# A change to a kernel

A Trainium2 kernel in Tile for eight cores. Each change is traced through the code before it is run; then its result is given, and at the end why.

## The inputs

From the reference program:

~~~python
D_MODEL = 1024
BATCH = 1
SEQ = 1024
DEPTH = 1
CTX_LEN = 256
GRID_W = 64
EPS = 1e-6
SSD_EXPAND = 2
D_INNER = SSD_EXPAND * D_MODEL
HEAD_DIM = 64
N_HEADS = D_INNER // HEAD_DIM
N_GROUPS = 8
HEADS_PER_GROUP = N_HEADS // N_GROUPS
D_STATE = 128
D_CONV = 5
CHUNK = 128
DT_MIN = 1e-3
DT_MAX = 1e-1
GS = N_GROUPS * D_STATE
CONV_DIM = D_INNER + 2 * GS
FFT_WIDTH = D_MODEL
FFT_GROUPS = 8
FFT_GROUP_DIM = FFT_WIDTH // FFT_GROUPS
N_BRANCH = 2
DT_START = CONV_DIM
Z_START = DT_START + 2 * N_HEADS
FFT_START = Z_START + D_INNER
GATE_START = FFT_START + FFT_WIDTH
IN_WIDTH = GATE_START + N_BRANCH * D_MODEL
SSD_IN_WIDTH = Z_START
D_FF = 256 * ((8 * D_MODEL + 3 * 256 - 1) // (3 * 256))
kernel_name = 'hybrid_ssd_fourier_dit_block'
_first_inputs = setup_float32
_narrow_inputs = setup_float32
~~~

The reference program's inputs, by name, type and shape, before any split over the cores:

~~~text
x: bfloat16 [1, 1024, 1024]
c: bfloat16 [1, 1024]
ctx: bfloat16 [1, 256, 1024]
c_ctx: bfloat16 [1024]
w_ada: bfloat16 [1, 1024, 6144]
b_ada: bfloat16 [1, 6144]
norm1_g: bfloat16 [1, 1024]
w_in: bfloat16 [1, 1024, 9280]
conv_w: bfloat16 [1, 5, 4096]
conv_b: bfloat16 [1, 4096]
dt_bias: bfloat16 [1, 2, 32]
a_log: bfloat16 [1, 2, 32]
d_skip: bfloat16 [1, 32]
ssd_norm_g: bfloat16 [1, 2048]
w_ssd_out: bfloat16 [1, 2048, 1024]
w_fft_out: bfloat16 [1, 1024, 1024]
w_o: bfloat16 [1, 1024, 1024]
norm2_g: bfloat16 [1, 1024]
w_ffn_in: bfloat16 [1, 1024, 5632]
w_ffn_out: bfloat16 [1, 2816, 1024]
final_g: bfloat16 [1024]
~~~

## The kernel

This version passes the check below.

~~~python
import math
from contextlib import ExitStack
import ml_dtypes
import numpy as np
import concourse.bass as bass
from concourse import mybir
from concourse.libnrt import PhysicalAddress, get_dma_mask_from_physical, logical_to_physical_core_id
F32 = mybir.dt.float32
BF = mybir.dt.bfloat16
ACT = mybir.ActivationFunctionType
ALU = mybir.AluOpType
EPS = 1e-6
ALL8 = ("core_a", "core_b", "hbm")
GROUPS = [list(range(8))]
def input_shard_spec():
    return {
        "dt_bias": (None, None, ALL8),
        "a_log": (None, None, ALL8),
        "d_skip": (None, ALL8),
        "ssd_norm_g": (None, ALL8),
    }
def _constants():
    i = np.arange(128)
    eye = np.eye(128)
    uf = (i[:, None] > i[None, :]).astype(float)
    ub = (i[:, None] < i[None, :]).astype(float)
    vf = (i[:, None] <= i[None, :]).astype(float)
    vb = (i[:, None] >= i[None, :]).astype(float)
    ones = np.ones((128, 128))
    def dft(n):
        j = np.arange(n)
        return np.exp(-2j * np.pi * np.outer(j, j) / n) / math.sqrt(n)
    r = np.kron(dft(16), np.eye(8))
    c = dft(128)
    w = np.kron(np.eye(2), dft(64))
    negf, negb = -1e30 * (1 - vf), -1e30 * (1 - vb)
    cols = [eye, uf, ub, vf, vb, ones, r.real, r.imag, c.real, c.imag, -c.imag, c.real, w.real, -w.imag, negf, negb]
    return np.concatenate(cols, axis=1).astype(ml_dtypes.bfloat16)
def kernel(tc, ins, outs):
    nc = tc.nc
    V, S, G, PE, SY = nc.vector, nc.scalar, nc.gpsimd, nc.tensor, nc.sync
    pid = nc.partition_id()
    const_np = _constants()
    cdram = nc.inline_tensor(const_np, name="k_consts")
    KB = 1024
    def dep(later, earlier, sync=True):
        cls = mybir.DependencyClass.Sync if sync else mybir.DependencyClass.NoSync
        tc.add_manual_dep(later.ins, earlier.ins.name, mybir.DependencyInfo(cls, mybir.DependencyReason.DATA), reason="order")
    with ExitStack() as st:
        P = st.enter_context(tc.sbuf_pool(name="persist", bufs=1))
        A = st.enter_context(tc.sbuf_pool(name="arena", bufs=1))
        pm = st.enter_context(tc.psum_pool(name="pm", bufs=2))
        pf = st.enter_context(tc.psum_pool(name="pf", bufs=2))
        pt = st.enter_context(tc.psum_pool(name="pt", bufs=2))
        py = st.enter_context(tc.psum_pool(name="py", bufs=2))
        def mm(name):
            return pm.tile([128, 512], F32, tag="mm", name=name)
        def fil(name):
            return pf.tile([128, 512], F32, tag="fil", name=name)
        def yb(name):
            return py.tile([128, 512], F32, tag="y", name=name)
        def tp(name, shape=(128, 1024), dt=BF):
            return pt.tile(list(shape), dt, tag="tp", name=name)
        def at(shape, dt, name, off, bufs=1):
            return A.tile(list(shape), dt, name=name, offset=off, bufs=bufs)
        crow = P.tile([16, 128], BF, name="crow")
        nrow = P.tile([8, 128], BF, name="nrow")
        bada = P.tile([2, 256], BF, name="bada")
        SY.dma_start(out=crow[0:8, :], in_=ins["c"][0, :].rearrange("(k p) -> k p", p=128))
        S.dma_start(out=crow[8:16, :], in_=ins["c_ctx"][:].rearrange("(k p) -> k p", p=128))
        K = P.tile([128, const_np.shape[1]], BF, name="K")
        SY.dma_start(out=K[:, 0:128], in_=cdram[:, 0:128])
        wa1 = at([128, 8, 256], BF, "wa1", 52 * KB)
        SY.dma_start(out=wa1[:], in_=ins["w_ada"][0, :, bass.ds(pid * 256, 256)].rearrange("(k p) n -> p k n", p=128))
        S.dma_start(out=bada[:, 0:256], in_=ins["b_ada"][0, bass.ds(pid * 256, 256)].partition_broadcast(2))
        S.dma_start(out=nrow[:], in_=ins["norm1_g"][0, :].rearrange("(k p) -> k p", p=128))
        xt = at([128, 10, 1024], BF, "xt", 0)
        def xload(b):
            src = ins["x"][0, 256 * b : 256 * b + 256, :] if b < 4 else ins["ctx"][0]
            return SY.dma_start(out=xt[:, 2 * b : 2 * b + 2, :], in_=src.rearrange("(b p) d -> p b d", p=128))
        xload(0)
        xload(1)
        w1 = at([128, 8, 512], BF, "w1", 94 * KB)
        wz = at([128, 8, 256], BF, "wz", 118 * KB)
        wf = at([128, 8, 128], BF, "wf", 122 * KB)
        wdt_all = at([128, 8, 64], BF, "wdt_all", 60 * KB)
        wdt = at([128, 8, 8], BF, "wdt", 61 * KB)
        def win(dst, c0, n):
            return SY.dma_start(out=dst, in_=ins["w_in"][0, :, c0 if isinstance(c0, slice) else bass.ds(c0, n)]
                                .rearrange("(k p) n -> p k n", p=128))
        prow = P.tile([24, 128], BF, name="prow")
        cw = ins["conv_w"][0]
        cb = ins["conv_b"][0]
        G.dma_start(out=prow[0:5, :], in_=cw[:, bass.ds(pid * 256, 128)])
        G.dma_start(out=prow[5:10, :], in_=cw[:, bass.ds(pid * 256 + 128, 128)])
        G.dma_start(out=prow[10:15, :], in_=cw[:, bass.ds(pid * 128 + 2048, 128)])
        G.dma_start(out=prow[15:20, :], in_=cw[:, bass.ds(pid * 128 + 3072, 128)])
        G.dma_start(out=prow[20:22, :], in_=cb[bass.ds(pid * 256, 256)].rearrange("(b c) -> b c", b=2))
        G.dma_start(out=prow[22:23, :], in_=cb[bass.ds(pid * 128 + 2048, 128)].unsqueeze(0))
        G.dma_start(out=prow[23:24, :], in_=cb[bass.ds(pid * 128 + 3072, 128)].unsqueeze(0))
        dtb = P.tile([128, 8], BF, name="dtb")
        G.dma_start(out=dtb[:], in_=ins["dt_bias"][0].rearrange("d j -> (d j)").partition_broadcast(128))
        alog = P.tile([128, 8], BF, name="alog")
        G.dma_start(out=alog[:], in_=ins["a_log"][0].rearrange("d j -> (d j)").partition_broadcast(128))
        ident = K[:, 0:128]
        idf = P.tile([128, 128], F32, name="idf")
        V.tensor_copy(idf[:], ident)
        epst = P.tile([128, 1], F32, name="epst")
        V.memset(epst[:], EPS)
        mhalf = P.tile([128, 10], F32, name="mhalf")
        V.memset(mhalf[:], -0.5)
        scr = P.tile([16, 128], BF, name="scr")
        S.activation(scr[:], crow[:], ACT.Silu)
        psc = tp("psc", (128, 24))
        PE.transpose(psc[:, 0:16], scr[:], ident[0:16, 0:16])
        scT = P.tile([128, 2, 8], BF, name="scT")
        V.tensor_copy(scT[:].rearrange("p v k -> p (v k)"), psc[:, 0:16])
        modT = P.tile([128, 16, 2], F32, name="modT")
        def modulation(wa, n, c0, rows, blk0, ps, late):
            mrow = P.tile([2, n], F32, name=f"mrow{c0}")
            for k in range(8):
                PE.matmul(ps[0:2, 0:n], scT[:, :, k], wa[:, k, :], start=k == 0, stop=k == 7)
            last = V.tensor_tensor(mrow[:], ps[0:2, 0:n], bada[:, c0 : c0 + n], ALU.add)
            with tc.collective(replica_groups=GROUPS, shared_outs=[rows[:]], sems=1) as cc:
                inc = cc.remote_dma_broadcast_einops(rows[:], mrow[:], remote_sem=cc.sems[0], repeat="R p f -> S p R f")
                cc.wait_inc(cc.sems[0], inc, acquire=[rows[:]])
            rv = rows[:].rearrange("v r (b p) -> v (r b) p", p=128)
            nb = n // 16
            pmod = (fil if late else tp)("pmod")
            pmod = pmod[:, 0 : 2 * nb].rearrange("p (b v) -> p b v", v=2) if late else pmod[:].bitcast(F32)[:, 0 : 2 * nb].rearrange("p (b v) -> p b v", v=2)
            for b in range(nb):
                PE.transpose(pmod[:, b, :], rv[:, b, :], idf[0:2, 0:2])
            V.tensor_copy(modT[:, blk0 : blk0 + nb, :], pmod)
            return last
        rows1 = at([2, 8, 256], F32, "rows1", 44 * KB)
        m1 = modulation(wa1, 256, 0, rows1, 0, mm("ada1"), False)
        pn1 = tp("pn1", (128, 8))
        PE.transpose(pn1[:], nrow[:], ident[0:8, 0:8])
        n1g = P.tile([128, 8], F32, name="n1g")
        V.tensor_copy(n1g[:], pn1[:])
        sc1 = P.tile([128, 8, 2], F32, name="sc1")
        V.scalar_tensor_tensor(sc1[:], modT[:, 8:16, :], 1.0, n1g[:].unsqueeze(2).to_broadcast([128, 8, 2]), ALU.add, ALU.mult)
        after_m1 = win(w1[:, :, 256:384], pid * 128 + 2048, 128)
        dep(after_m1, m1)
        wa2 = at([128, 8, 512], BF, "wa2", 36 * KB)
        seq = [after_m1, win(w1[:, :, 384:512], pid * 128 + 3072, 128), win(w1[:, :, 0:256], pid * 256, 256), xload(2), xload(3), xload(4),
               win(wdt_all[:], slice(4096, 4160), 64),
               SY.dma_start(out=K[:, 128:], in_=cdram[:, 128:]),
               SY.dma_start(out=wa2[:], in_=ins["w_ada"][0, :, bass.ds(pid * 512 + 2048, 512)].rearrange("(k p) n -> p k n", p=128))]
        for e0, e1 in zip(seq[:-1], seq[1:]):
            dep(e1, e0, sync=False)
        wg = [None] * 4
        for i in (2, 3, 0, 1):
            t = at([128, 8, 512], BF, f"wg{i}", (62 + 8 * i) * KB)
            dep(SY.dma_start(out=t[:], in_=ins["w_in"][0, :, 7232 + 512 * i : 7744 + 512 * i].rearrange("(k p) n -> p k n", p=128)), seq[-1], sync=False)
            wg[i] = t
        win(wz[:], pid * 256 + 4160, 256)
        win(wf[:], pid * 128 + 6208, 128)
        xown = P.tile([128, 1024], BF, name="xown")
        SY.dma_start(out=xown[:], in_=ins["x"][0, bass.ds(pid * 128, 128), :])
        fg = P.tile([128, 1024], BF, name="fg")
        SY.dma_start(out=fg[:], in_=ins["final_g"][:].partition_broadcast(128))
        UF, UB, VF, VB, ONES = (K[:, 128 * i : 128 * i + 128] for i in range(1, 6))
        R16, C1, C2 = K[:, 768:1024], K[:, 1024:1280], K[:, 1280:1536]
        WR, WN = K[:, 1536:1664], K[:, 1664:1792]
        NEG = (K[:, 1792:1920], K[:, 1920:2048])
        VD = (VF, VB)
        hT = at([128, 8, 1280], BF, "hT", 124 * KB)
        junk = at([128, 1024], BF, "junk", 56 * KB)
        junk2 = at([128, 1024], BF, "junk2", 58 * KB)
        ss = P.tile([128, 10], F32, name="ss")
        rstd = P.tile([128, 10], F32, name="rstd")
        upad = at([128, 4, 1288], BF, "upad", 102 * KB)
        SEG = ((0, 512, 2), (512, 512, 514), (1024, 256, 1030))
        for b in range(4):
            for z0, z1 in ((0, 2), (1026, 1030), (1286, 1288)):
                V.memset(upad[:, b, z0:z1], 0.0)
        pdt = fil("pdt")
        pows = []
        hev = []
        NORM = ((0, 4, 0, 0), (4, 4, 512, 0), (8, 2, 1024, 1))
        for gi, (b0, nb, t0, vec) in enumerate(NORM):
            for b in range(b0, b0 + nb):
                if b % 2:
                    st_ = S.activation(junk[:], xt[:, b, :], ACT.Square, accum_out=ss[:, b : b + 1])
                else:
                    st_ = V.tensor_tensor_reduce(junk2[:], xt[:, b, :], xt[:, b, :], 1.0, 0.0, ALU.mult, ALU.add, ss[:, b : b + 1])
                if b == 0:
                    dep(st_, m1, sync=False)
                if gi > 0:
                    dep(st_, hev[-8 + 2 + 2 * ((b - b0) // 2) + b % 2], sync=False)
            sl = slice(b0, b0 + nb)
            V.tensor_scalar(ss[:, sl], ss[:, sl], 1.0 / 1024, EPS, ALU.mult, ALU.add)
            pows.append(G.tensor_tensor(rstd[:, sl], ss[:, sl], mhalf[:, 0:nb], ALU.pow))
            for b in range(b0, b0 + nb):
                V.tensor_scalar(xt[:, b, :], xt[:, b, :], rstd[:, b : b + 1], None, ALU.mult)
            for k in range(8):
                ps = tp("xT", (128, 512))
                for b in range(nb):
                    PE.transpose(ps[:, 128 * b : 128 * b + 128], xt[:, b0 + b, 128 * k : 128 * k + 128], ident)
                o = hT[:, k, t0 : t0 + 128 * nb]
                if k % 2:
                    hev.append(S.activation(o, ps[:, 0 : 128 * nb], ACT.Identity, bias=modT[:, k, vec : vec + 1], scale=sc1[:, k, vec : vec + 1]))
                else:
                    hev.append(V.tensor_scalar(o, ps[:, 0 : 128 * nb], sc1[:, k, vec : vec + 1], modT[:, k, vec : vec + 1], ALU.mult, ALU.add))
        def project(gi):
            t0, n, u0 = SEG[gi]
            for b in (2, 3, 0, 1):
                ps = mm("u")
                for k in range(8):
                    PE.matmul(ps[:, 0:n], w1[:, k, 128 * b : 128 * b + 128], hT[:, k, t0 : t0 + n], start=k == 0, stop=k == 7)
                if b % 2 or gi:
                    S.copy(upad[:, b, u0 : u0 + n], ps[:, 0:n])
                else:
                    V.tensor_copy(upad[:, b, u0 : u0 + n], ps[:, 0:n])
        project(0)
        prow2 = P.tile([42, 128], BF, name="prow2")
        dsk = P.tile([2, 2], BF, name="dsk")
        for o, i in ((prow2[0:8, :], ins["norm2_g"][0, :].rearrange("(k p) -> k p", p=128)),
                     (prow2[8:10, :], ins["ssd_norm_g"][0, :].rearrange("(k p) -> k p", p=128)),
                     (prow2[10:42, :], ins["b_ada"][0, 2048:6144].rearrange("(b c) -> b c", b=32)),
                     (dsk[:], ins["d_skip"][0, :].rearrange("(b j) -> b j", b=2))):
            dep(G.dma_start(out=o, in_=i), pows[-1], sync=False)
        ppar = tp("ppar", (128, 64))
        PE.transpose(ppar[:, 0:24], prow[:], ident[0:24, 0:24])
        par = P.tile([128, 24], F32, name="par")
        dep(V.tensor_copy(par[:], ppar[:, 0:24]), hev[-1], sync=False)
        cwt, cbt = par[:, 0:20], par[:, 20:24]
        xbc = at([128, 4, 1280], BF, "xbc", 144 * KB)
        CSEG = ((0, 510, 2), (510, 514, 512), (1024, 256, 1030))
        held = []
        def conv_vec(eng, b, gi):
            t0, n, u0 = CSEG[gi]
            acc = A.tile([128, 514], F32, name="acc", tag=f"acc{b}", offset=20 * KB, bufs=3)
            for i in range(5):
                src = upad[:, b, u0 - 2 + i : u0 - 2 + i + n]
                w = cwt[:, 5 * b + i : 5 * b + i + 1]
                if i == 0:
                    eng.tensor_scalar(acc[:, 0:n], src, w, None, ALU.mult)
                else:
                    eng.scalar_tensor_tensor(acc[:, 0:n], src, w, acc[:, 0:n], ALU.mult, ALU.add)
            held.append((b, t0, n, acc))
        diag = at([128, 15, 128], BF, "diag", 113 * KB)
        for i in range(15):
            V.tensor_scalar(diag[:, i, :], ident, cwt[:, i + 5 * (i // 10) : i + 5 * (i // 10) + 1], None, ALU.mult)
        V.tensor_copy(wdt[:].rearrange("p k (d j) -> p k d j", d=2),
                      wdt_all[:].rearrange("p k (d h) -> p k d h", d=2)[:, :, :, bass.ds(pid * 4, 4)])
        for b in range(10):
            for k in range(8):
                PE.matmul(pdt[:, 8 * b : 8 * b + 8], hT[:, k, 128 * b : 128 * b + 128], wdt[:, k, :], start=k == 0, stop=k == 7)
        raw = P.tile([128, 10, 8], F32, name="raw")
        V.tensor_tensor(raw[:], pdt[:, 0:80].rearrange("p (c e) -> p c e", e=8), dtb[:].unsqueeze(1).to_broadcast([128, 10, 8]), ALU.add)
        pre = S.preload_act_table_set("natural_log_exp_and_others")
        dep(pre, hev[-1], sync=False)
        ab = P.tile([128, 10, 8], F32, name="ab")
        i0 = S.activation(ab[:], raw[:], ACT.Abs)
        dep(i0, pre, sync=False)
        S.activation(ab[:], ab[:], ACT.Exp, scale=-1.0)
        S.activation(ab[:], ab[:], ACT.Ln, bias=1.0)
        dt = P.tile([128, 10, 8], F32, name="dt")
        V.scalar_tensor_tensor(dt[:], raw[:], 0.0, ab[:], ALU.max, ALU.add)
        aneg = P.tile([128, 8], F32, name="aneg")
        i1 = S.activation(aneg[:], alog[:], ACT.Exp)
        dep(i1, i0, sync=False)
        a = P.tile([128, 10, 8], F32, name="a")
        V.scalar_tensor_tensor(a[:], dt[:], -1.0, aneg[:].unsqueeze(1).to_broadcast([128, 10, 8]), ALU.mult, ALU.mult)
        abf = P.tile([128, 10, 8], BF, name="abf")
        V.tensor_copy(abf[:], a[:])
        pdec = tp("pdec", (128, 2, 10, 8), F32)
        PE.matmul(pdec[:, 0, :, 0:4], UF, abf[:, :, 0:4], start=True, stop=True)
        PE.matmul(pdec[:, 0, :, 4:8], UB, abf[:, :, 4:8], start=True, stop=True)
        PE.matmul(pdec[:, 1, :, 0:4], ONES, abf[:, :, 0:4], start=True, stop=True)
        for k in range(10):
            PE.matmul(pdec[:, 1, k, 4:8], ONES, abf[:, 7 - k if k < 8 else k, 4:8], start=True, stop=True)
        dec = P.tile([128, 2, 10, 8], F32, name="dec")
        dexp = S.activation(dec[:], pdec[:, 0:2], ACT.Exp)
        wS = P.tile([128, 10, 8], F32, name="wS")
        wsi = V.tensor_tensor(wS[:], dt[:], dec[:, 0], ALU.mult)
        V.tensor_tensor(wS[:, 8, 0:4], wS[:, 8, 0:4], dec[:, 1, 9, 0:4], ALU.mult)
        V.tensor_tensor(wS[:, 9, 4:8], wS[:, 9, 4:8], dec[:, 1, 8, 4:8], ALU.mult)
        wSb = P.tile([128, 10, 8], BF, name="wSb")
        V.tensor_copy(wSb[:], wS[:])
        decb = P.tile([128, 8, 8], BF, name="decb")
        V.tensor_copy(decb[:], dec[:, 1, 0:8])
        dtb16 = P.tile([128, 8, 8], BF, name="dtb16")
        V.tensor_copy(dtb16[:], dt[:, 0:8])
        for gi in range(3):
            if gi:
                project(gi)
            conv_vec(V, 2, gi)
        def decayed(c):
            av = A.tile([128, 8, 128], BF, name="av", tag="av", offset=58 * KB, bufs=2)
            for d in range(2):
                G.tensor_tensor(av[:, 4 * d : 4 * d + 4, :], VD[d].unsqueeze(1).to_broadcast([128, 4, 128]),
                                abf[:, c, 4 * d : 4 * d + 4].unsqueeze(2).to_broadcast([128, 4, 128]), ALU.mult)
            return av
        avs = [decayed(0), decayed(1)]
        drow = P.tile([2, 2, 64], BF, name="drow")
        dep(V.tensor_copy(drow[:], dsk[:].unsqueeze(2).to_broadcast([2, 2, 64])), wsi, sync=False)
        ppar2 = pf.tile([128, 64], BF, tag="fil", name="ppar2")
        PE.transpose(ppar2[:, 0:42], prow2[:], ident[0:42, 0:42])
        PE.transpose(ppar2[:, 42:44], drow[:].rearrange("b j p -> b (j p)"), ident[0:2, 0:2])
        par2 = P.tile([128, 44], F32, name="par2")
        V.tensor_copy(par2[:], ppar2[:, 0:44])
        n2g, gain, badaT, dskip = par2[:, 0:8], par2[:, 8:10], par2[:, 10:42], par2[:, 42:44]
        ddiag = P.tile([128, 2, 128], BF, name="ddiag")
        for b in range(2):
            V.tensor_scalar(ddiag[:, b, :], ident, dskip[:, b : b + 1], None, ALU.mult)
        pa2 = mm("ada2")
        for b in range(4):
            for k in range(8):
                PE.matmul(pa2[:, b : b + 1], wa2[:, k, 128 * b : 128 * b + 128], scT[:, 0, k : k + 1], start=k == 0, stop=k == 7)
        m2 = P.tile([128, 4], F32, name="m2")
        V.tensor_copy(m2[:], pa2[:, 0:4])
        mod2 = P.tile([128, 8, 4], F32, name="mod2")
        with tc.collective(replica_groups=GROUPS, shared_outs=[mod2[:]], sems=1) as cc:
            inc = cc.remote_dma_broadcast_einops(mod2[:], m2[:], remote_sem=cc.sems[0], repeat="R p f -> S p R f")
            cc.wait_inc(cc.sems[0], inc, acquire=[mod2[:]])
        silus = []
        for b, t0, n, acc in held:
            silus.append(S.activation(xbc[:, b, t0 : t0 + n], acc[:, 0:n], ACT.Silu, bias=cbt[:, b : b + 1]))
            dep(silus[-1], dexp, sync=False)
        def conv_pe(b, g):
            for t0, n, u0 in (SEG[2], SEG[0], SEG[1]):
                ps = mm("cv")
                for i in range(5):
                    PE.matmul(ps[:, 0:n], diag[:, 5 * g + i, :], upad[:, b, u0 - 2 + i : u0 - 2 + i + n], start=i == 0, stop=i == 4)
                silus.append(S.activation(xbc[:, b, t0 : t0 + n], ps[:, 0:n], ACT.Silu, bias=cbt[:, b : b + 1]))
                dep(silus[-1], dexp, sync=False)
        conv_pe(0, 0)
        conv_pe(1, 1)
        def wload(dst, src, n):
            for k in range(0, n, 2):
                SY.dma_start(out=dst[:, k : k + 2, :], in_=src[128 * k : 128 * (k + 2), :].rearrange("(k p) n -> p k n", p=128))
        wfo = at([128, 8, 1024], BF, "wfo", 0)
        wload(wfo, ins["w_fft_out"][0], 8)
        xtk = at([128, 8, 4, 64], BF, "xtk", 16 * KB)
        ent = at([128, 8, 2, 4, 64], BF, "ent", 36 * KB)
        btk, xws = {}, {}
        def tokens(c):
            ps = tp("tok", (128, 384))
            for b in range(3):
                PE.transpose(ps[:, 128 * b : 128 * b + 128], xbc[:, b, 128 * c : 128 * c + 128], ident)
            btk[c] = P.tile([128, 128], BF, name="btk", tag="btk", bufs=10)
            V.tensor_copy(btk[c][:], ps[:, 256:384])
            if c < 8:
                xk = xtk[:, c]
            else:
                xk = P.tile([128, 4, 64], BF, name="xkc", tag="xkc", bufs=2)[:]
            S.copy(xk.rearrange("p j d -> p (j d)"), ps[:, 0:256])
            xws[c] = A.tile([128, 8, 64], BF, name="xw", offset=44 * KB, bufs=10)
            V.tensor_tensor(xws[c][:].rearrange("p (d j) e -> p d j e", d=2), xk.unsqueeze(1).to_broadcast([128, 2, 4, 64]),
                            wSb[:, c, :].rearrange("p (d j) -> p d j", d=2).unsqueeze(3).to_broadcast([128, 2, 4, 64]), ALU.mult)
        def step(i):
            ps = yb("st")
            for d in range(2):
                o = ps[:, 256 * d : 256 * d + 256]
                if i == 0:
                    for w in range(2):
                        PE.matmul(o, btk[8 + w][:], xws[8 + w][:, 4 * d : 4 * d + 4, :], start=w == 0, stop=w == 1)
                else:
                    c = 8 - i if d else i - 1
                    PE.matmul(o, btk[c][:], xws[c][:, 4 * d : 4 * d + 4, :], start=True, stop=True)
            new = ent[:, i].rearrange("p d j e -> p (d j e)")
            if i == 0:
                V.tensor_copy(new, ps[:])
            else:
                old = A.tile([128, 8, 64], BF, name="old", bufs=2, offset=54 * KB)
                V.tensor_tensor(old[:], ent[:, i - 1].rearrange("p d j e -> p (d j) e"), decb[:, i - 1, :].unsqueeze(2).to_broadcast([128, 8, 64]), ALU.mult)
                V.tensor_tensor(new, old[:].rearrange("p a e -> p (a e)"), ps[:], ALU.add)
        for c in (9, 8, 0, 7, 1, 6, 2, 5, 3, 4):
            tokens(c)
        conv_pe(3, 2)
        for i in range(8):
            step(i)
        mods = P.tile([128, 32], F32, name="mods")
        V.tensor_tensor(mods[:], mod2[:].rearrange("p r f -> p (r f)"), badaT, ALU.add)
        g1h = P.tile([128, 8], F32, name="g1h")
        V.tensor_scalar(g1h[:], mods[:, 0:8], 0.5, None, ALU.mult)
        sc2 = P.tile([128, 8], F32, name="sc2")
        V.scalar_tensor_tensor(sc2[:], mods[:, 16:24], 1.0, n2g, ALU.add, ALU.mult)
        hown = P.tile([128, 8, 128], BF, name="hown")
        V.tensor_copy(hown[:], hT[:, :, bass.ds(pid * 128, 128)])
        th = P.tile([128, 16, 128], BF, name="th")
        pre0 = S.preload_act_table_set("exp_and_others")
        dep(pre0, silus[-1], sync=False)
        gtanh, ylast = [], []
        def gates(i, pool):
            ps = pool("g")
            for q in range(4):
                for k in range(8):
                    g_ = PE.matmul(ps[:, 128 * q : 128 * q + 128], wg[i][:, k, 128 * q : 128 * q + 128], hown[:, k, :], start=k == 0, stop=k == 7)
                    if i < 2 and q == k == 0:
                        dep(g_, ylast[-1], sync=False)
            gtanh.append(S.activation(th[:, 4 * i : 4 * i + 4, :].rearrange("p a t -> p (a t)"), ps[:], ACT.Tanh, scale=0.5))
            dep(gtanh[-1], pre0, sync=False)
        gates(2, fil)
        gates(3, fil)
        pxo = pf.tile([128, 1024], BF, tag="fil", name="pxo")
        for k in range(8):
            PE.transpose(pxo[:, 128 * k : 128 * k + 128], xown[:, 128 * k : 128 * k + 128], ident)
        xoT = P.tile([128, 8, 128], BF, name="xoT")
        S.copy(xoT[:].rearrange("p k t -> p (k t)"), pxo[:])
        wso = [at([128, 8, 1024], BF, "wso0", 20 * KB), at([128, 8, 1024], BF, "wso1", 78 * KB)]
        wload(wso[0], ins["w_ssd_out"][0], 8)
        wload(wso[1], ins["w_ssd_out"][0, 1024:2048, :], 8)
        ysend = P.tile([128, 8, 2, 128], BF, name="ysend")
        yrecv = P.tile([128, 8, 2, 128], BF, name="yrecv")
        zs = P.tile([128, 2, 1024], BF, name="zs")
        V.tensor_scalar(gain, gain, 0.5, None, ALU.mult)
        exps = []
        Ms, eas, xdts = {}, {}, {}
        def stage1(c):
            tk = slice(128 * c, 128 * c + 128)
            av = avs[c] if c < 2 else decayed(c)
            pd = mm("pd")
            for d in range(2):
                PE.matmul(pd[:], (UF, UB)[d], av[:, 4 * d : 4 * d + 4, :], start=d == 0, stop=d == 1)
            E = at([128, 4, 128], BF, "E", 94 * KB, 3)
            exps.append(S.activation(E[:].rearrange("p j l -> p (j l)"), pd[:], ACT.Exp))
            dep(exps[-1], pre0, sync=False)
            pe = mm("pe")
            for jl in range(2):
                PE.matmul(pe[64 * jl : 64 * jl + 64, :], ONES[:, 0:64], av[:].rearrange("p (g jl) l -> p jl g l", jl=2)[:, jl], start=True, stop=True)
            xdts[c] = at([128, 2, 4, 64], BF, "xdt", 97 * KB, 3)
            G.tensor_tensor(xdts[c][:], xtk[:, c].unsqueeze(1).to_broadcast([128, 2, 4, 64]),
                            dtb16[:, c, :].rearrange("p (d j) -> p d j", d=2).unsqueeze(3).to_broadcast([128, 2, 4, 64]), ALU.mult)
            eas[c] = at([128, 512], BF, "ea", 104 * KB, 3)
            exps.append(S.activation(eas[c][:], pe[:], ACT.Exp))
            dep(exps[-1], pre0, sync=False)
            pc = tp("pc", (128, 128), F32)
            PE.matmul(pc[:], xbc[:, 2, tk], xbc[:, 3, tk], start=True, stop=True)
            cbm = at([128, 2, 128], BF, "cbm", 116 * KB, 2)
            V.tensor_tensor(cbm[:], pc[:].unsqueeze(1).to_broadcast([128, 2, 128]), K[:, 384:640].rearrange("p (d l) -> p d l", d=2), ALU.mult)
            Ms[c] = at([128, 2, 4, 128], BF, "M", 100 * KB, 2)
            V.tensor_tensor(Ms[c][:], E[:].unsqueeze(1).to_broadcast([128, 2, 4, 128]), cbm[:].unsqueeze(2).to_broadcast([128, 2, 4, 128]), ALU.mult)
        def stage2(c, yp):
            tk = slice(128 * c, 128 * c + 128)
            yo = tp("yo", (128, 512), F32)
            for d in range(2):
                for b in range(2):
                    PE.matmul(yo[:, 256 * d + 128 * b : 256 * d + 128 * b + 128], ent[:, 7 - c if d else c, d, 2 * b : 2 * b + 2, :].rearrange("p j e -> p (j e)"),
                              xbc[:, 3, tk], start=True, stop=True)
            tm = at([128, 2, 2, 128], BF, "tm", 107 * KB, 2)
            V.tensor_tensor(tm[:].rearrange("p d a l -> p (d a l)"), yo[:], eas[c][:], ALU.mult)
            with tc.manual_schedule(engines={mybir.EngineType.PE}):
                for b in range(2):
                    o = yp[:, 256 * b + 128 * (c % 2) : 256 * b + 128 * (c % 2) + 128]
                    PE.matmul(o, ddiag[:, b, :], xbc[:, b, tk], start=True, stop=False)
                    for d in range(2):
                        PE.matmul(o, ident, tm[:, d, b, :], start=False, stop=False)
                    for d in range(2):
                        for jl in range(2):
                            e = 2 * b + jl
                            ylast.append(PE.matmul(o[64 * jl : 64 * jl + 64, :], xdts[c][:, d, e, :], Ms[c][:, d, e, :], start=False, stop=d == 1))
        half = {}
        def epilogue_a(q, yp):
            y2 = at([128, 512], F32, "y2", 109 * KB, 2)
            V.tensor_tensor(y2[:].rearrange("p (b t) -> p b t", b=2), yp[:].rearrange("p (b t) -> p b t", b=2),
                            zs[:, :, 256 * q : 256 * q + 256], ALU.mult)
            sq = at([128, 512], BF, "sq", 113 * KB, 2)
            S.activation(sq[:], y2[:], ACT.Square)
            pss = tp("pss", (128, 2), F32)
            for w in range(2):
                for b in range(2):
                    PE.matmul(pss[:, w : w + 1], sq[:, 256 * b + 128 * w : 256 * b + 128 * w + 128], ONES[:, 0:1], start=b == 0, stop=b == 1)
            ms = P.tile([128, 2], F32, name="ms", bufs=2)
            V.tensor_scalar(ms[:], pss[:], 1.0 / 1024, EPS, ALU.mult, ALU.add)
            G.tensor_tensor(ms[:], ms[:], mhalf[:, 0:2], ALU.pow)
            half[q] = y2, ms
        def epilogue_b(q):
            y2, ms = half[q]
            rh = P.tile([128, 2, 2], BF, name="rh", bufs=2)
            V.tensor_copy(rh[:, 0], ms[:])
            V.tensor_tensor(rh[:, 1], ms[:], rh[:, 0], ALU.subtract)
            pb = tp("pb", (128, 256), F32)
            for w in range(2):
                for i in range(2):
                    PE.matmul(pb[:, 128 * w : 128 * w + 128], rh[:, i, w : w + 1].to_broadcast([128, 128]), ident, start=i == 0, stop=i == 1)
            for b in range(2):
                V.scalar_tensor_tensor(ysend[:, 2 * q : 2 * q + 2, b, :], y2[:, 256 * b : 256 * b + 256].rearrange("p (c l) -> p c l", l=128),
                                       gain[:, b : b + 1], pb[:].rearrange("p (c l) -> p c l", l=128), ALU.mult, ALU.mult)
        ftm = at([128, 8, 128], BF, "ftm", 52 * KB)
        fg_t = at([128, 2, 16, 64], BF, "fg_t", 54 * KB)
        fh = at([128, 8, 256], BF, "fh", 44 * KB)
        fsend = P.tile([128, 8, 128], BF, name="fsend")
        frecv = P.tile([128, 8, 128], BF, name="frecv")
        hv = hT[:, :, 0:1024].rearrange("p k (i o) -> p k o i", o=8)
        def zunit(t0, b):
            ps = fil("z")
            for k in range(8):
                PE.matmul(ps[:], wz[:, k, 128 * b : 128 * b + 128], hT[:, k, t0 : t0 + 512], start=k == 0, stop=k == 7)
            zt = at([128, 512], BF, "zt", 48 * KB, 2)
            dep(S.activation(zt[:], ps[:], ACT.Tanh, scale=0.5), pre0, sync=False)
            return V.scalar_tensor_tensor(zs[:, b, t0 : t0 + 512], zt[:], 1.0, ps[:], ALU.add, ALU.mult)
        def f0(g2):
            ps = fil("f")
            for w in range(4):
                for k in range(8):
                    PE.matmul(ps[:, 128 * w : 128 * w + 128], hv[:, k, 4 * g2 + w, :], wf[:, k, :], start=k == 0, stop=k == 7)
            V.tensor_copy(ftm[:, 4 * g2 : 4 * g2 + 4, :].rearrange("p a c -> p (a c)"), ps[:])
        def f1(q):
            ps = fil("f1")
            for w in range(2):
                PE.matmul(ps[:, 256 * w : 256 * w + 256], ftm[:, 2 * q + w, :], R16, start=True, stop=True)
            V.tensor_copy(fg_t[:].rearrange("p c r (w o) -> p o (c r) w", o=8)[:, 2 * q : 2 * q + 2],
                   ps[:].rearrange("p (o r w) -> p o r w", o=2, w=8))
        def f2(q):
            fgv = fg_t[:].rearrange("p c r w -> p c (r w)")
            ps = fil("f2")
            for w in range(2):
                kb = 2 * q + w
                PE.matmul(ps[:, 256 * w : 256 * w + 256], fgv[:, 0, 128 * kb : 128 * kb + 128], C1, start=True, stop=False)
                PE.matmul(ps[:, 256 * w : 256 * w + 256], fgv[:, 1, 128 * kb : 128 * kb + 128], C2, start=False, stop=True)
            S.copy(fh[:, 2 * q : 2 * q + 2, :].rearrange("p a c -> p (a c)"), ps[:])
        def f3(q):
            ps = fil("f3")
            for w in range(4):
                kb = 4 * q + w
                PE.matmul(ps[:, 128 * w : 128 * w + 128], fh[:, kb, 0:128], WR, start=True, stop=False)
                PE.matmul(ps[:, 128 * w : 128 * w + 128], fh[:, kb, 128:256], WN, start=False, stop=True)
            S.copy(fsend[:, 4 * q : 4 * q + 4, :].rearrange("p a c -> p (a c)"), ps[:])
        def fexchange():
            with tc.collective(replica_groups=GROUPS, shared_outs=[frecv[:]], sems=1) as cc:
                inc = cc.remote_dma_broadcast_einops(frecv[:], fsend[:], remote_sem=cc.sems[0], rearrange="R p S f -> S p R f")
                cc.wait_inc(cc.sems[0], inc, acquire=[frecv[:]])
        fillers = {
            0: lambda: (zunit(0, 0), f0(0)),
            1: lambda: (zunit(0, 1), f0(1)),
            2: lambda: [f1(q) for q in range(4)],
            3: lambda: [f2(q) for q in range(4)],
            4: lambda: ([f3(q) for q in range(2)], zunit(512, 0), fexchange()),
            5: lambda: zunit(512, 1),
        }
        stage1(0)
        stage1(1)
        for c in range(8):
            q = c // 2
            if c < 6:
                stage1(c + 2)
            if c % 2 == 0:
                yp = yb("yp")
            stage2(c, yp)
            if c in fillers:
                fillers[c]()
            if c % 2:
                epilogue_a(q, yp)
            elif q:
                epilogue_b(q - 1)
        epilogue_b(3)
        with tc.collective(replica_groups=GROUPS, shared_outs=[yrecv[:]], sems=1) as cc:
            inc = cc.remote_dma_broadcast_einops(yrecv[:].rearrange("p r b f -> p r (b f)"), ysend[:].rearrange("p r b f -> p r (b f)"),
                                                 remote_sem=cc.sems[0], rearrange="R p S f -> S p R f")
            cc.wait_inc(cc.sems[0], inc, acquire=[yrecv[:]])
        wo = at([128, 8, 1024], BF, "wo", 124 * KB)
        wload(wo, ins["w_o"][0], 8)
        mg = at([128, 8, 128], F32, "mg", 54 * KB)
        mT = at([128, 8, 128], BF, "mT", 52 * KB)
        for h in range(2):
            ps = mm("pf")
            for q in range(4):
                for k in range(8):
                    f_ = PE.matmul(ps[:, 128 * q : 128 * q + 128], wfo[:, k, 512 * h + 128 * q : 512 * h + 128 * q + 128], frecv[:, k, :], start=k == 0, stop=k == 7)
                    if q == k == 0:
                        dep(f_, ylast[-1], sync=False)
            V.scalar_tensor_tensor(mg[:, 4 * h : 4 * h + 4, :].rearrange("p k t -> p (k t)"),
                                   th[:, 8 + 4 * h : 12 + 4 * h, :].rearrange("p k t -> p (k t)"), 1.0, ps[:], ALU.add, ALU.mult)
        gates(0, fil)
        gates(1, fil)
        tmp = at([128, 512], F32, "tmp", 60 * KB)
        first_merge = None
        for h in range(2):
            ps = mm("ps")
            for q in range(4):
                for k in range(16):
                    m_ = PE.matmul(ps[:, 128 * q : 128 * q + 128], wso[k // 8][:, k % 8, 512 * h + 128 * q : 512 * h + 128 * q + 128], yrecv[:, k // 2, k % 2, :], start=k == 0, stop=k == 15)
                    first_merge = first_merge or m_
                n = 4 * h + q
                V.scalar_tensor_tensor(tmp[:, 128 * q : 128 * q + 128], th[:, n, :], 1.0, ps[:, 128 * q : 128 * q + 128], ALU.add, ALU.mult)
                V.tensor_tensor(mT[:, n, :], tmp[:, 128 * q : 128 * q + 128], mg[:, n, :], ALU.add)
        chunks = [(512 * i, min(512, 2816 - 512 * i)) for i in range(6)]
        spots = [44, 62, 70, 36, 0, 8, 94, 102, 20, 110, 118, 140]
        wff = {}
        for i in range(6):
            c0, n = chunks[i]
            for kind in range(2):
                t = at([128, 8, n], BF, f"wfi{i}_{kind}", spots[2 * i + kind] * KB)
                for hh in range(2):
                    dm = SY.dma_start(out=t[:, 4 * hh : 4 * hh + 4, :],
                                      in_=ins["w_ffn_in"][0, 512 * hh : 512 * hh + 512, 2816 * kind + c0 : 2816 * kind + c0 + n].rearrange("(k p) n -> p k n", p=128))
                    if 2 * i + kind >= 1:
                        dep(dm, first_merge)
                wff[kind, i] = t
        xnT = at([128, 8, 128], F32, "xnT", 16 * KB)
        sq2 = at([128, 8, 128], BF, "sq2", 58 * KB)
        pn = tp("pn", (128, 128), F32)
        pre2 = S.preload_act_table_set("natural_log_exp_and_others")
        dep(pre2, gtanh[-1], sync=False)
        for h in range(2):
            ps = mm("po")
            for q in range(4):
                n = 4 * h + q
                for k in range(8):
                    PE.matmul(ps[:, 128 * q : 128 * q + 128], wo[:, k, 128 * n : 128 * n + 128], mT[:, k, :], start=k == 0, stop=k == 7)
                V.scalar_tensor_tensor(xnT[:, n, :], ps[:, 128 * q : 128 * q + 128], g1h[:, n : n + 1], xoT[:, n, :], ALU.mult, ALU.add)
                dep(S.activation(sq2[:, n, :], xnT[:, n, :], ACT.Square), pre2, sync=False)
        for n in range(8):
            PE.matmul(pn[:], ONES, sq2[:, n, :], start=n == 0, stop=n == 7)
        rs2 = P.tile([128, 128], F32, name="rs2")
        S.activation(rs2[:], pn[:], ACT.Ln, scale=1.0 / 1024, bias=epst[:])
        rexp = S.activation(rs2[:], rs2[:], ACT.Exp, scale=-0.5)
        h2 = at([128, 8, 128], BF, "h2", 54 * KB)
        for n in range(8):
            V.scalar_tensor_tensor(h2[:, n, :], xnT[:, n, :], sc2[:, n : n + 1], rs2[:], ALU.mult, ALU.mult)
            if n % 2:
                V.tensor_scalar(h2[:, n, :], h2[:, n, :], mods[:, 8 + n : 9 + n], None, ALU.add)
            else:
                last_h2 = S.activation(h2[:, n, :], h2[:, n, :], ACT.Identity, bias=mods[:, 8 + n : 9 + n])
        pre3 = S.preload_act_table_set("silu_and_others")
        dep(pre3, last_h2, sync=False)
        aT = at([128, 22, 128], BF, "aT", 144 * KB)
        wfoo = []
        for i, o in enumerate((78, 124, 44, 62)):
            t = at([128, 22, 256], BF, f"wfoo{i}", o * KB)
            for hh in range(2):
                SY.dma_start(out=t[:, 11 * hh : 11 * hh + 11, :],
                             in_=ins["w_ffn_out"][0, 1408 * hh : 1408 * hh + 1408, 256 * i : 256 * i + 256].rearrange("(k p) n -> p k n", p=128))
            wfoo.append(t)
        for i in range(6):
            c0, n = chunks[i]
            pgu = []
            for kind in range(2):
                ps = mm("pg")
                for q in range(n // 128):
                    for k in range(8):
                        PE.matmul(ps[:, 128 * q : 128 * q + 128], wff[kind, i][:, k, 128 * q : 128 * q + 128], h2[:, k, :], start=k == 0, stop=k == 7)
                pgu.append(ps)
            sg = P.tile([128, 512], BF, name="sg", bufs=2)
            last_silu = S.activation(sg[:, 0:n], pgu[0][:, 0:n], ACT.Silu)
            V.tensor_tensor(aT[:, 4 * i : 4 * i + n // 128, :].rearrange("p k t -> p (k t)"), pgu[1][:, 0:n], sg[:, 0:n], ALU.mult)
        orecv = [at([128, 7, 256], BF, f"orecv{h}", 4 * h * KB) for h in range(4)]
        for h in range(4):
            V.memset(orecv[h][:], 0.0)
        xo = at([128, 8, 128], F32, "xo", 150 * KB)
        sq3 = P.tile([128, 8, 128], BF, name="sq3")
        pre4 = S.preload_act_table_set("natural_log_exp_and_others")
        dep(pre4, last_silu, sync=False)
        pt3 = [yb("pt3"), yb("pt3")]
        p3 = fil("p3")
        for n in range(8):
            ps = mm("pof")
            for k in range(22):
                PE.matmul(ps[:, 0:128], wfoo[n // 2][:, k, 128 * (n % 2) : 128 * (n % 2) + 128], aT[:, k, :], start=k == 0, stop=k == 21)
            V.scalar_tensor_tensor(xo[:, n, :], ps[:, 0:128], mods[:, 24 + n : 25 + n], xnT[:, n, :], ALU.mult, ALU.add)
            dep(S.activation(sq3[:, n, :], xo[:, n, :], ACT.Square), pre4, sync=False)
            PE.transpose(pt3[n // 4][:, 128 * (n % 4) : 128 * (n % 4) + 128], xo[:, n, :], idf[:])
            PE.matmul(p3[:, 0:1], sq3[:, n, :], ONES[:, 0:1], start=n == 0, stop=n == 7)
            if n == 3:
                xf = at([128, 512], F32, "xf", 36 * KB)
                V.tensor_tensor(xf[:], pt3[0][:], fg[:, 0:512], ALU.mult)
        r3 = P.tile([128, 1], F32, name="r3")
        S.activation(r3[:], p3[:, 0:1], ACT.Ln, scale=1.0 / 1024, bias=epst[:])
        S.activation(r3[:], r3[:], ACT.Exp, scale=-0.5)
        ob = at([128, 1024], BF, "ob", 60 * KB)
        for h in range(2):
            hs = slice(256 * h, 256 * h + 256)
            S.activation(ob[:, 512 * h : 512 * h + 256], xf[:, 256 * h : 256 * h + 256], ACT.Copy, scale=r3[:])
            V.scalar_tensor_tensor(ob[:, 512 * h + 256 : 512 * h + 512], pt3[1][:, 256 * h : 256 * h + 256], r3[:], fg[:, 512 + 256 * h : 768 + 256 * h], ALU.mult, ALU.mult)
        COL = (0, 512, 256, 768)
        for h in range(4):
            SY.dma_start(out=outs[0][0][0:128, COL[h] : COL[h] + 256], in_=ob[:, 256 * h : 256 * h + 256])
        def phys(r, arm):
            return logical_to_physical_core_id(arm.logical - arm.logical % 8 + r, arm.node_id_4, trn_type="TRN2")
        with tc.collective(replica_groups=GROUPS, shared_outs=[o[:] for o in orecv], sems=4) as cc:
            for arm in tc.SwitchCoreId([mybir.EngineType.Pool], n=256):
                dst = phys(0, arm)
                pa = PhysicalAddress.from_phys(dst)
                mask = get_dma_mask_from_physical(arm.pa.phys, dst)
                inc = sum(bin(get_dma_mask_from_physical(phys(r, arm), dst)).count("1") for r in range(1, 8))
                r = arm.logical % 8
                if r == 0:
                    cc.wait_entry_barrier(synchronizes=[o[:] for o in orecv])
                    for h in range(4):
                        cc.wait_inc(cc.sems[h], inc, acquire=[orecv[h][:]])
                else:
                    for h in range(4):
                        cc.remote_dma(orecv[h][:, r - 1, :], ob[:, 256 * h : 256 * h + 256], remote_sem=cc.sems[h], pid=pa.pnc, routing_id=pa.rid, dma_engine_mask=mask)
        for h in range(4):
            SY.dma_start(out=outs[0][0][128:, COL[h] : COL[h] + 256].rearrange("(r p) f -> p r f", p=128), in_=orecv[h][:])
~~~

## The check

Each version is built for the chip and then run in the instruction-level simulator with its race detector on. The run must end, and the outputs must be finite and agree with the reference within bounds. A version can fail by a data race, a semaphore race, a deadlock, NaN or inf, wrong values, a read of memory that it has not written, or a refusal by the build. The simulator fills memory that was never written with NaN and refuses most reads of bytes that still belong to an earlier tile. Tile gives a tile its slot at its first write; tiles of one tag take their slots in the order in which the code first writes them, while other ready work may be reordered; a deadlock over slots is found when the kernel is built.

## Change 1, to the kernel above

~~~diff
--- before.py
+++ after.py
@@ -280,8 +280,9 @@
         V.tensor_tensor(wS[:, 9, 4:8], wS[:, 9, 4:8], dec[:, 1, 8, 4:8], ALU.mult)
         wSb = P.tile([128, 10, 8], BF, name="wSb")
         V.tensor_copy(wSb[:], wS[:])
-        decb = P.tile([128, 8, 8], BF, name="decb")
-        V.tensor_copy(decb[:], dec[:, 1, 0:8])
+        decb = at([128, 7, 8, 64], BF, "decb", 28 * KB)
+        for k in range(7):
+            G.tensor_copy(decb[:, k], dec[:, 1, k, :].unsqueeze(2).to_broadcast([128, 8, 64]))
         dtb16 = P.tile([128, 8, 8], BF, name="dtb16")
         V.tensor_copy(dtb16[:], dt[:, 0:8])
         for gi in range(3):
@@ -349,7 +350,7 @@
                 xk = P.tile([128, 4, 64], BF, name="xkc", tag="xkc", bufs=2)[:]
             S.copy(xk.rearrange("p j d -> p (j d)"), ps[:, 0:256])
             xws[c] = A.tile([128, 8, 64], BF, name="xw", offset=44 * KB, bufs=10)
-            V.tensor_tensor(xws[c][:].rearrange("p (d j) e -> p d j e", d=2), xk.unsqueeze(1).to_broadcast([128, 2, 4, 64]),
+            (G if c in (8, 7, 6, 4) else V).tensor_tensor(xws[c][:].rearrange("p (d j) e -> p d j e", d=2), xk.unsqueeze(1).to_broadcast([128, 2, 4, 64]),
                             wSb[:, c, :].rearrange("p (d j) -> p d j", d=2).unsqueeze(3).to_broadcast([128, 2, 4, 64]), ALU.mult)
         def step(i):
             ps = yb("st")
@@ -366,7 +367,7 @@
                 V.tensor_copy(new, ps[:])
             else:
                 old = A.tile([128, 8, 64], BF, name="old", bufs=2, offset=54 * KB)
-                V.tensor_tensor(old[:], ent[:, i - 1].rearrange("p d j e -> p (d j) e"), decb[:, i - 1, :].unsqueeze(2).to_broadcast([128, 8, 64]), ALU.mult)
+                V.tensor_tensor(old[:], ent[:, i - 1].rearrange("p d j e -> p (d j) e"), decb[:, i - 1], ALU.mult)
                 V.tensor_tensor(new, old[:].rearrange("p a e -> p (a e)"), ps[:], ALU.add)
         for c in (9, 8, 0, 7, 1, 6, 2, 5, 3, 4):
             tokens(c)
@@ -425,14 +426,14 @@
             xdts[c] = at([128, 2, 4, 64], BF, "xdt", 97 * KB, 3)
             G.tensor_tensor(xdts[c][:], xtk[:, c].unsqueeze(1).to_broadcast([128, 2, 4, 64]),
                             dtb16[:, c, :].rearrange("p (d j) -> p d j", d=2).unsqueeze(3).to_broadcast([128, 2, 4, 64]), ALU.mult)
-            eas[c] = at([128, 512], BF, "ea", 104 * KB, 3)
+            eas[c] = at([128, 512], BF, "ea", 108 * KB, 3)
             exps.append(S.activation(eas[c][:], pe[:], ACT.Exp))
             dep(exps[-1], pre0, sync=False)
             pc = tp("pc", (128, 128), F32)
             PE.matmul(pc[:], xbc[:, 2, tk], xbc[:, 3, tk], start=True, stop=True)
             cbm = at([128, 2, 128], BF, "cbm", 116 * KB, 2)
             V.tensor_tensor(cbm[:], pc[:].unsqueeze(1).to_broadcast([128, 2, 128]), K[:, 384:640].rearrange("p (d l) -> p d l", d=2), ALU.mult)
-            Ms[c] = at([128, 2, 4, 128], BF, "M", 100 * KB, 2)
+            Ms[c] = at([128, 2, 4, 128], BF, "M", 100 * KB, 4)
             V.tensor_tensor(Ms[c][:], E[:].unsqueeze(1).to_broadcast([128, 2, 4, 128]), cbm[:].unsqueeze(2).to_broadcast([128, 2, 4, 128]), ALU.mult)
         def stage2(c, yp):
             tk = slice(128 * c, 128 * c + 128)
@@ -441,11 +442,11 @@
                 for b in range(2):
                     PE.matmul(yo[:, 256 * d + 128 * b : 256 * d + 128 * b + 128], ent[:, 7 - c if d else c, d, 2 * b : 2 * b + 2, :].rearrange("p j e -> p (j e)"),
                               xbc[:, 3, tk], start=True, stop=True)
-            tm = at([128, 2, 2, 128], BF, "tm", 107 * KB, 2)
+            tm = at([128, 2, 2, 128], BF, "tm", 111 * KB, 2)
             V.tensor_tensor(tm[:].rearrange("p d a l -> p (d a l)"), yo[:], eas[c][:], ALU.mult)
             with tc.manual_schedule(engines={mybir.EngineType.PE}):
                 for b in range(2):
-                    o = yp[:, 256 * b + 128 * (c % 2) : 256 * b + 128 * (c % 2) + 128]
+                    o = yp[:, 128 * b : 128 * b + 128]
                     PE.matmul(o, ddiag[:, b, :], xbc[:, b, tk], start=True, stop=False)
                     for d in range(2):
                         PE.matmul(o, ident, tm[:, d, b, :], start=False, stop=False)
@@ -454,32 +455,21 @@
                             e = 2 * b + jl
                             ylast.append(PE.matmul(o[64 * jl : 64 * jl + 64, :], xdts[c][:, d, e, :], Ms[c][:, d, e, :], start=False, stop=d == 1))
         half = {}
-        def epilogue_a(q, yp):
-            y2 = at([128, 512], F32, "y2", 109 * KB, 2)
-            V.tensor_tensor(y2[:].rearrange("p (b t) -> p b t", b=2), yp[:].rearrange("p (b t) -> p b t", b=2),
-                            zs[:, :, 256 * q : 256 * q + 256], ALU.mult)
-            sq = at([128, 512], BF, "sq", 113 * KB, 2)
+        def epilogue_a(c, yp):
+            y2 = at([128, 2, 128], F32, "y2", 113 * KB, 2)
+            V.tensor_tensor(y2[:], yp[:, 0:256].rearrange("p (b t) -> p b t", b=2), zs[:, :, 128 * c : 128 * c + 128], ALU.mult)
+            sq = at([128, 2, 128], BF, "sq", 115 * KB, 2)
             S.activation(sq[:], y2[:], ACT.Square)
-            pss = tp("pss", (128, 2), F32)
-            for w in range(2):
-                for b in range(2):
-                    PE.matmul(pss[:, w : w + 1], sq[:, 256 * b + 128 * w : 256 * b + 128 * w + 128], ONES[:, 0:1], start=b == 0, stop=b == 1)
-            ms = P.tile([128, 2], F32, name="ms", bufs=2)
-            V.tensor_scalar(ms[:], pss[:], 1.0 / 1024, EPS, ALU.mult, ALU.add)
-            G.tensor_tensor(ms[:], ms[:], mhalf[:, 0:2], ALU.pow)
-            half[q] = y2, ms
-        def epilogue_b(q):
-            y2, ms = half[q]
-            rh = P.tile([128, 2, 2], BF, name="rh", bufs=2)
-            V.tensor_copy(rh[:, 0], ms[:])
-            V.tensor_tensor(rh[:, 1], ms[:], rh[:, 0], ALU.subtract)
-            pb = tp("pb", (128, 256), F32)
-            for w in range(2):
-                for i in range(2):
-                    PE.matmul(pb[:, 128 * w : 128 * w + 128], rh[:, i, w : w + 1].to_broadcast([128, 128]), ident, start=i == 0, stop=i == 1)
             for b in range(2):
-                V.scalar_tensor_tensor(ysend[:, 2 * q : 2 * q + 2, b, :], y2[:, 256 * b : 256 * b + 256].rearrange("p (c l) -> p c l", l=128),
-                                       gain[:, b : b + 1], pb[:].rearrange("p (c l) -> p c l", l=128), ALU.mult, ALU.mult)
+                PE.matmul(yp[:, 256:384], ONES, sq[:, b, :], start=b == 0, stop=b == 1)
+            rb = at([128, 128], F32, "rb", 117 * KB, 2)
+            V.tensor_scalar(rb[:], yp[:, 256:384], 1.0 / 1024, EPS, ALU.mult, ALU.add)
+            G.tensor_tensor(rb[:], rb[:], mhalf[:, 0:1].to_broadcast([128, 128]), ALU.pow)
+            half[c] = y2, rb
+        def epilogue_b(c):
+            y2, rb = half[c]
+            for b in range(2):
+                V.scalar_tensor_tensor(ysend[:, c, b, :], y2[:, b, :], gain[:, b : b + 1], rb[:], ALU.mult, ALU.mult)
         ftm = at([128, 8, 128], BF, "ftm", 52 * KB)
         fg_t = at([128, 2, 16, 64], BF, "fg_t", 54 * KB)
         fh = at([128, 8, 256], BF, "fh", 44 * KB)
@@ -498,12 +488,12 @@
             for w in range(4):
                 for k in range(8):
                     PE.matmul(ps[:, 128 * w : 128 * w + 128], hv[:, k, 4 * g2 + w, :], wf[:, k, :], start=k == 0, stop=k == 7)
-            V.tensor_copy(ftm[:, 4 * g2 : 4 * g2 + 4, :].rearrange("p a c -> p (a c)"), ps[:])
+            S.copy(ftm[:, 4 * g2 : 4 * g2 + 4, :].rearrange("p a c -> p (a c)"), ps[:])
         def f1(q):
             ps = fil("f1")
             for w in range(2):
                 PE.matmul(ps[:, 256 * w : 256 * w + 256], ftm[:, 2 * q + w, :], R16, start=True, stop=True)
-            V.tensor_copy(fg_t[:].rearrange("p c r (w o) -> p o (c r) w", o=8)[:, 2 * q : 2 * q + 2],
+            S.copy(fg_t[:].rearrange("p c r (w o) -> p o (c r) w", o=8)[:, 2 * q : 2 * q + 2],
                    ps[:].rearrange("p (o r w) -> p o r w", o=2, w=8))
         def f2(q):
             fgv = fg_t[:].rearrange("p c r w -> p c (r w)")
@@ -535,19 +525,16 @@
         stage1(0)
         stage1(1)
         for c in range(8):
-            q = c // 2
             if c < 6:
                 stage1(c + 2)
-            if c % 2 == 0:
-                yp = yb("yp")
+            yp = yb("yp")
             stage2(c, yp)
             if c in fillers:
                 fillers[c]()
-            if c % 2:
-                epilogue_a(q, yp)
-            elif q:
-                epilogue_b(q - 1)
-        epilogue_b(3)
+            epilogue_a(c, yp)
+            if c:
+                epilogue_b(c - 1)
+        epilogue_b(7)
         with tc.collective(replica_groups=GROUPS, shared_outs=[yrecv[:]], sems=1) as cc:
             inc = cc.remote_dma_broadcast_einops(yrecv[:].rearrange("p r b f -> p r (b f)"), ysend[:].rearrange("p r b f -> p r (b f)"),
                                                  remote_sem=cc.sems[0], rearrange="R p S f -> S p R f")
~~~

### Trace

1. The hunks in order.
- `decb` moves from a persist tile to arena 28 KB, shape [128, 7, 8, 64] bf16, filled by seven `G.tensor_copy`.
- `xws[c]` for c in (8, 7, 6, 4) is produced on G instead of V.
- `step` reads `decb[:, i - 1]` without a broadcast.
- `ea` moves from 104 to 108 KB; `M` gets 4 buffers at 100 KB.
- `tm` moves from 107 to 111 KB; the accumulation target becomes `yp[:, 128 * b : 128 * b + 128]`.
- `epilogue_a` and `epilogue_b` work per chunk: `y2` at 113 KB, `sq` at 115 KB, `rb` at 117 KB; the sum of squares goes into `yp[:, 256:384]`; the `pss` and `pb` tiles, `ms` and `rh` go away.
- `f0` and `f1` evacuate with `S.copy`.
- The main loop takes one `yp` per chunk, and calls `epilogue_a(c, yp)` every trip and `epilogue_b(c - 1)` one trip later.

2. `decb`: 7·8·64·2 = 7168 B, so 28 to 35 KB. `xt` is 0–20 KB, the three `acc` buffers take about 3·2056 B from 20 KB (to about 26 KB), and `wa2` and `ent` start at 36 KB. The next tenant is `wso0`, 20–36 KB, whose loads are written after `for i in range(8): step(i)`. Does `wso0` land on `decb` while step 7 still reads it? It is a later tile over the same bytes, and Tile orders its first write behind the release of the earlier tile. The SY queue holds that load back, but step 7 needs no later SY load, so no cycle forms. Reads go i − 1 = 0 to 6, and seven rows are written. The operands are SBUF on GpSimd, which is legal. This closes.

3. `xws` on G: inputs are `xk` (SBUF, from `S.copy`) and `wSb` (SBUF); GpSimd reads no PSUM here. The consumer `PE.matmul(o, btk[c][:], xws[c]...)` gets its dependency from Tile. The ten slots at 44–54 KB are unchanged and ten tiles are written. Closed by the operand list.

4. Arena map for the chunk loop, in KB: `E` 94–97, `xdt` 97–100, `M` 4·2 = 100–108, `ea` 108–111, `tm` 111–113, `y2` 2·1 = 113–115, `sq` 2·0.5 = 115–116, `cbm` 2·0.5 = 116–117, `rb` 2·0.5 = 117–118, `wz` from 118. No two overlap. Earlier tenants `w1` (94–102), `upad` (102–112.1) and `diag` (113–116.75) have all ended by `conv_pe(3, 2)`, which is written before the loop. This closes.

5. `yp` slots: tag "y" has two banks, and there are now eight `yp` tiles after eight `st` tiles. `yp` for c = 2 takes the bank of c = 0, whose last reader is `V.tensor_scalar(rb[:], yp[:, 256:384], ...)` in `epilogue_a(0)`, written on trip 0. Every release precedes the reuse in program order, so there is no slot cycle. `y2` and `rb` of chunk c are read by `epilogue_b(c)` on trip c + 1, after `epilogue_a(c + 1)`; two live tiles fit two slots, and trip c + 2 writes a third only after that release.

6. PSUM flags: does the `start=b == 0` matmul into columns 256:384 break the y sums? The Trainium skill's PSUM page says `first_mm` clears bits over the whole 2 KiB bank × quadrants, not data. The y groups have ended by then: `sq` depends on `y2`, and `y2` reads the finished sums. Inside `stage2`, b = 0 completes under `manual_schedule` before b = 1 starts. The data in 0:256 is not accumulated onto afterwards. This closes.

7. Arithmetic of the new norm: `ONES` as stationary with `sq[:, b, :]` sums over 128 partitions and broadcasts the sum to every partition, so `rb` equals the old `ms` spread along partitions. GpSimd `pow` has SBUF operands only. `ysend[:, c, b, :]` is [128, 128], matching `y2[:, b, :]` and `rb`. The values agree with the former version as long as the inputs exist.

8. Inputs of `epilogue_a`: the line is `V.tensor_tensor(y2[:], yp[:, 0:256]..., zs[:, :, 128 * c : 128 * c + 128], ALU.mult)`. It reads both b rows of `zs`. Who writes them? Only `zunit`: `V.scalar_tensor_tensor(zs[:, b, t0 : t0 + 512], ...)`. The fillers, which no hunk alters, are 0: `zunit(0, 0)`, 1: `zunit(0, 1)`, 4: `zunit(512, 0)`, 5: `zunit(512, 1)`.

9. By hand, trip c = 0: `stage2(0)`, then filler 0 writes `zs[:, 0, 0:512]`, then `epilogue_a(0, yp)` reads `zs[:, 0, 0:128]` and `zs[:, 1, 0:128]`. The second range is written by `zunit(0, 1)`, which is called on trip 1. Does anything earlier write it? `zs = P.tile([128, 2, 1024], BF, name="zs")` has no memset, and the pool gives it its own persist slot. So the read precedes the first write. Could reordering rescue it? In the traced order the read comes before the write, so Tile records a write-after-read edge that keeps the `zunit(0, 1)` write behind the read.

10. Previously, `if c % 2: epilogue_a(q, yp)` ran first at c = 1, after filler 1, so both b rows for 0:512 stood written. Trip c = 1 in the new code: both rows exist, 128:256, fine. Trips 2 and 3 are also fine. Trip c = 4: filler 4 writes `zs[:, 0, 512:1024]`, and `epilogue_a(4)` reads `zs[:, 1, 512:640]`, which only filler 5 writes. This is the same fault again. Trips 5 to 7 are fine.

11. Consequence: for chunks 0 and 4 the b = 1 half of `y2` comes from bytes filled with NaN. `sq` for b = 1 then puts NaN in the sum, and `rb` and all of `ysend[:, 0]` and `ysend[:, 4]` follow.

12. Remaining: `S.copy` in `f0` and `f1` reads PSUM and writes bf16 SBUF, which the ScalarE page allows; the output pattern of `f1` has three free dims, as before. These evacuations add no slots. This closes.

13. Weighing: the layout, slots, banks and engines all close. The certain fault, on every schedule, is the read of `zs[:, 1, 0:128]` in `epilogue_a(0)` before `zunit(0, 1)` writes it, repeated at chunk 4. The root is a read of never-written memory; NaN is what it would carry onward. The forecast is a failure by an unwritten read, with NaN as the nearest alternative label.

Verdict before the run: it reads memory that it has not written, or goes out of bounds (chance of passing: 3 in 100).

### Result

The version read memory that it had not written, or went out of bounds.

~~~text
concourse.bass_interp.WorkerFailure: Worker process crashed during simulation: 1 (exit code 1), 2 (exit code 1), 3 (exit code 1), 4 (exit code 1), 5 (exit code 1), 6 (exit code 1), 7 (exit code 1), 8 (exit code 1)
Worker 1 raised RuntimeError: Attempt to read data for sbuf tensor zs_1064 (id: 111) accessed memory that's partially uninitialized
(The other workers' errors are in this exception's `raised`, and on stderr.)
~~~

## Trying a fix

Steps 9 and 10 found this fault. The message's partially uninitialized `zs_1064` is the `zs` tile of those steps. Worker 1's error is the one printed; all eight crashed. The repair must supply both rows of each 512-column half before `epilogue_a(0)` and `epilogue_a(4)`.

~~~diff
--- before.py
+++ after.py
@@ -516,10 +516,9 @@
                 cc.wait_inc(cc.sems[0], inc, acquire=[frecv[:]])
         fillers = {
-            0: lambda: (zunit(0, 0), f0(0)),
-            1: lambda: (zunit(0, 1), f0(1)),
+            0: lambda: (zunit(0, 0), zunit(0, 1)),
+            1: lambda: (f0(0), f0(1)),
             2: lambda: [f1(q) for q in range(4)],
             3: lambda: [f2(q) for q in range(4)],
-            4: lambda: ([f3(q) for q in range(2)], zunit(512, 0), fexchange()),
-            5: lambda: zunit(512, 1),
+            4: lambda: ([f3(q) for q in range(2)], zunit(512, 0), zunit(512, 1), fexchange()),
         }
         stage1(0)
~~~

Fillers 0 and 4 now write both rows of their half before the same trip's epilogue, so every range of `zs` is written before its first read. Both `f0` calls still precede `f1`. The number of `fil` and `zt` tiles is unchanged, and each result is consumed within its own call, so two slots suffice. The per-chunk `yp` banks and the denser arena map were never run to the end, which leaves some risk of a hidden fault. Chance of passing: 88 in 100.

The patched version passed the check.

The pass confirms that both rows of each half of `zs` are written before the per-chunk epilogues read them; the patched version was not run on a chip. The patch cures the fault by moving calls, and no part of change 1 is given up. It moves `f0(0)` to trip 1 and puts `zunit(512, 1)` before `fexchange()`, so that filler work sits in other trips than before. Its two parts, the change to fillers 0 and 1 and the change to fillers 4 and 5, were run only together.

## Why change 1 failed

A read traced before the write of its bytes takes the old bytes; this follows from the code's order plus the message. The old kernel was protected by `if c % 2:`: its first epilogues over each half ran at c = 1 and c = 5, after fillers 1 and 5. On a chip the read would take whatever SBUF held and carry it into `ysend`, so wrong values would follow (not run).

The trace in hindsight. The forecast of the failure was right, by the true cause. Steps 8 to 10 decided it: the unchanged fillers against the per-trip read, at chunks 0 and 4. The NaN of step 11 was not reached, since the simulator refused the read itself. Step 9's write-after-read edge rests on Tile's dependency tracking. The patched version's pass settles, for the simulator only, the layout, `yp` slot and PSUM doubts of steps 2 to 6.

To carry over. When a consumer is moved from once per pair of trips to every trip, list for each trip which producer calls have already been written, for every row and column range that it reads.
